# Semaphore counts and waits around the gate and head transfers of the attention loop, with some waits dropped there and in the convolution loop

A Trainium2 kernel in raw Bass, reviewed for correctness before it was run.

## The reference

~~~python
import math
import jax
import jax.numpy as jnp
from jax import lax
import numpy as np
import jax, jax.numpy as jnp
D_MODEL = 1024
BATCH = 1
SEQ = 1024
DEPTH = 1
D_MIX = D_MODEL
D_CONV = D_MIX // 2
CONV_GROUPS = 8
D_GLA = D_MIX - D_CONV
GLA_HEADS = 4
HEAD_V = D_GLA // GLA_HEADS
HEAD_K = HEAD_V // 2
D_GLA_K = GLA_HEADS * HEAD_K
GATE_RANK = 16
GATE_NORMALIZER = 16.0
CHUNK = 64
D_FF = 2816
CONV_WIDTH = 3
EPS = 1e-6
SPLIT_SIZES = (D_CONV, D_CONV, D_CONV,
               D_GLA_K, D_GLA_K, D_GLA, D_GLA,
               GATE_RANK, GATE_RANK)
D_IN = sum(SPLIT_SIZES)
def rmsnorm(x, g):
    xf = x.astype(jnp.float32)
    y = xf * lax.rsqrt(jnp.mean(xf * xf, axis=-1, keepdims=True) + EPS)
    return (y * g.astype(jnp.float32)).astype(x.dtype)
def dwconv3(x, w):
    xp = jnp.pad(x, ((0, 0), (1, 1), (0, 0)))
    return w[0] * xp[:, :-2] + w[1] * xp[:, 1:-1] + w[2] * xp[:, 2:]
def split_cols(p):
    idx, acc = [], 0
    for s in SPLIT_SIZES[:-1]:
        acc += s
        idx.append(acc)
    return jnp.split(p, idx, axis=-1)
def gla_chunked(q, k, v, log_a):
    b_, h_, L, dk = q.shape
    dv = v.shape[-1]
    n = L // CHUNK
    q = q.reshape(b_, h_, n, CHUNK, dk)
    k = k.reshape(b_, h_, n, CHUNK, dk)
    v = v.reshape(b_, h_, n, CHUNK, dv)
    cum = jnp.cumsum(log_a.reshape(b_, h_, n, CHUNK, dk), axis=3)
    cum_last = cum[:, :, :, -1:, :]
    q_in = q * jnp.exp(cum)
    k_in = k * jnp.exp(-cum)
    k_out = k * jnp.exp(cum_last - cum)
    mask = jnp.tril(jnp.ones((CHUNK, CHUNK), dtype=bool))
    scores = jnp.einsum('bhnid,bhnjd->bhnij', q_in, k_in)
    scores = jnp.where(mask, scores, 0.0)
    o_intra = jnp.einsum('bhnij,bhnje->bhnie', scores, v)
    kv = jnp.einsum('bhnjd,bhnje->bhnde', k_out, v)
    decay = jnp.exp(cum_last[:, :, :, 0, :])
    def step(state, inp):
        d_n, kv_n = inp
        return d_n[..., None] * state + kv_n, state
    _, s_prev = lax.scan(step, jnp.zeros((b_, h_, dk, dv), jnp.float32),
                         (jnp.moveaxis(decay, 2, 0), jnp.moveaxis(kv, 2, 0)))
    s_prev = jnp.moveaxis(s_prev, 0, 2)
    o_inter = jnp.einsum('bhnid,bhnde->bhnie', q_in, s_prev)
    return (o_intra + o_inter).reshape(b_, h_, L, dv)
def to_heads(t, d_head):
    b_, L, _ = t.shape
    return t.reshape(b_, L, -1, d_head).transpose(0, 2, 1, 3)
def gate_log_decay(lr, w_up, bias):
    pre = (lr @ w_up + bias).astype(jnp.float32)
    return jax.nn.log_sigmoid(pre) / GATE_NORMALIZER
def mixer(h, w_in, conv_a, gate_up_fwd, gate_bias_fwd, gate_up_bwd, gate_bias_bwd,
          gla_head_norm, w_out):
    p = h @ w_in
    gb, gc, gv, q, k, v, go, lr_f, lr_b = split_cols(p)
    y_a = gb * dwconv3(gc * gv, conv_a)
    la_f = gate_log_decay(lr_f, gate_up_fwd, gate_bias_fwd)
    la_b = gate_log_decay(lr_b, gate_up_bwd, gate_bias_bwd)
    qh = to_heads(q, HEAD_K).astype(jnp.float32) * (HEAD_K ** -0.5)
    kh = to_heads(k, HEAD_K).astype(jnp.float32)
    vh = to_heads(v, HEAD_V).astype(jnp.float32)
    af = to_heads(la_f, HEAD_K)
    ab = to_heads(la_b, HEAD_K)
    flip = lambda t: jnp.flip(t, axis=2)
    o_f = gla_chunked(qh, kh, vh, af)
    o_b = flip(gla_chunked(flip(qh), flip(kh), flip(vh), flip(ab)))
    o = o_f + o_b
    o = o * lax.rsqrt(jnp.mean(o * o, axis=-1, keepdims=True) + EPS) * gla_head_norm.astype(jnp.float32)
    b_, _, L, _ = o.shape
    o = o.transpose(0, 2, 1, 3).reshape(b_, L, D_GLA).astype(h.dtype)
    y_b = jax.nn.silu(go) * o
    y = jnp.concatenate([y_a, y_b], axis=-1)
    return y @ w_out
def conv_mlp(h, w_up, conv_w, w_down):
    u = dwconv3(h @ w_up, conv_w)
    gate, val = jnp.split(u, 2, axis=-1)
    return (jax.nn.silu(gate) * val) @ w_down
def first_inputs(seed: int = 0) -> dict:
    key = jax.random.key(seed)
    ks = jax.random.split(key, 20)
    f32 = jnp.float32
    nrm = lambda k, shape, scale: jax.random.normal(k, shape, f32) * scale
    gain = lambda k, shape: 1.0 + 0.05 * jax.random.normal(k, shape, f32)
    return {
        "x": jax.random.normal(ks[0], (BATCH, SEQ, D_MODEL), f32),
        "norm_mix_pre": gain(ks[1], (DEPTH, D_MODEL)),
        "norm_mix_post": gain(ks[2], (DEPTH, D_MODEL)),
        "norm_ffn_pre": gain(ks[3], (DEPTH, D_MODEL)),
        "norm_ffn_post": gain(ks[4], (DEPTH, D_MODEL)),
        "w_in": nrm(ks[5], (DEPTH, D_MODEL, D_IN), D_MODEL ** -0.5),
        "conv_a": nrm(ks[6], (DEPTH, CONV_WIDTH, D_CONV), CONV_WIDTH ** -0.5),
        "gate_up_fwd": nrm(ks[7], (DEPTH, GATE_RANK, D_GLA_K), GATE_RANK ** -0.5),
        "gate_bias_fwd": nrm(ks[8], (DEPTH, D_GLA_K), 0.1),
        "gate_up_bwd": nrm(ks[9], (DEPTH, GATE_RANK, D_GLA_K), GATE_RANK ** -0.5),
        "gate_bias_bwd": nrm(ks[10], (DEPTH, D_GLA_K), 0.1),
        "gla_head_norm": gain(ks[11], (DEPTH, HEAD_V)),
        "w_out": nrm(ks[12], (DEPTH, D_MIX, D_MODEL), D_MIX ** -0.5),
        "w_up": nrm(ks[13], (DEPTH, D_MODEL, 2 * D_FF), D_MODEL ** -0.5),
        "conv_ffn": nrm(ks[14], (DEPTH, CONV_WIDTH, 2 * D_FF), CONV_WIDTH ** -0.5),
        "w_down": nrm(ks[15], (DEPTH, D_FF, D_MODEL), D_FF ** -0.5),
    }
def first_block(x, norm_mix_pre, norm_mix_post, norm_ffn_pre, norm_ffn_post, w_in, conv_a,
              gate_up_fwd, gate_bias_fwd, gate_up_bwd, gate_bias_bwd, gla_head_norm,
              w_out, w_up, conv_ffn, w_down):
    for l in range(DEPTH):
        h = rmsnorm(x, norm_mix_pre[l])
        y = mixer(h, w_in[l], conv_a[l], gate_up_fwd[l], gate_bias_fwd[l], gate_up_bwd[l],
                  gate_bias_bwd[l], gla_head_norm[l], w_out[l])
        x = x + rmsnorm(y, norm_mix_post[l])
        h = rmsnorm(x, norm_ffn_pre[l])
        y = conv_mlp(h, w_up[l], conv_ffn[l], w_down[l])
        x = x + rmsnorm(y, norm_ffn_post[l])
    return x
N_MIXERS = 2
RMS_EPS = 1e-6
MLA_HEADS = 8
QK_NOPE_DIM = 128
QK_ROPE_DIM = 64
V_HEAD_DIM = 128
Q_LORA_RANK = 384
KV_LORA_RANK = 256
ROPE_THETA = 10000.0
Q_BLOCK = 128
MLA_WIDTH = MLA_HEADS * V_HEAD_DIM
MLA_QK_DIM = QK_NOPE_DIM + QK_ROPE_DIM
MLA_IN_WIDTH = Q_LORA_RANK + KV_LORA_RANK + QK_ROPE_DIM + MLA_WIDTH
HYENA_WIDTH = D_MODEL
HYENA_ORDER = 2
SHORT_CONV = 3
POS_EMB_DIM = 33
POS_BANDS = (POS_EMB_DIM - 1) // 2
FILTER_HIDDEN = 64
N_DIRS = 2
DECAY_TARGET = 1e-2
FAST_DECAY_PCT = 0.3
SLOW_DECAY_PCT = 1.5
MIN_DECAY = math.log(DECAY_TARGET) / SLOW_DECAY_PCT
MAX_DECAY = math.log(DECAY_TARGET) / FAST_DECAY_PCT
FILTER_OUT_GAIN = 0.05
HYENA_IN_WIDTH = (HYENA_ORDER + 1) * HYENA_WIDTH + HYENA_WIDTH
def rms_norm(x, g):
    xf = x.astype(jnp.float32)
    y = xf * lax.rsqrt(jnp.mean(xf * xf, axis=-1, keepdims=True) + RMS_EPS)
    return (y * g.astype(jnp.float32)).astype(x.dtype)
def rope_tables(L):
    inv = 1.0 / (ROPE_THETA ** (jnp.arange(0, QK_ROPE_DIM, 2, dtype=jnp.float32) / QK_ROPE_DIM))
    ang = jnp.arange(L, dtype=jnp.float32)[:, None] * inv[None, :]
    return jnp.cos(ang), jnp.sin(ang)
def apply_rope(x, cos, sin):
    xf = x.astype(jnp.float32)
    x1, x2 = xf[..., :QK_ROPE_DIM // 2], xf[..., QK_ROPE_DIM // 2:]
    out = jnp.concatenate([x1 * cos - x2 * sin, x1 * sin + x2 * cos], axis=-1)
    return out.astype(x.dtype)
def mla_mixer(h, w_in, q_norm, w_uq, kv_norm, w_ukv, w_out):
    B, L, _ = h.shape
    proj = h @ w_in
    s1 = Q_LORA_RANK
    s2 = s1 + KV_LORA_RANK
    s3 = s2 + QK_ROPE_DIM
    c_q, c_kv, k_pe, gate = proj[..., :s1], proj[..., s1:s2], proj[..., s2:s3], proj[..., s3:]
    q = (rms_norm(c_q, q_norm) @ w_uq).reshape(B, L, MLA_HEADS, MLA_QK_DIM)
    q_nope, q_pe = q[..., :QK_NOPE_DIM], q[..., QK_NOPE_DIM:]
    kv = (rms_norm(c_kv, kv_norm) @ w_ukv).reshape(B, L, MLA_HEADS, QK_NOPE_DIM + V_HEAD_DIM)
    k_nope, v = kv[..., :QK_NOPE_DIM], kv[..., QK_NOPE_DIM:]
    cos, sin = rope_tables(L)
    q_pe = apply_rope(q_pe, cos[:, None, :], sin[:, None, :])
    k_pe = apply_rope(k_pe, cos, sin)
    scale = MLA_QK_DIM ** -0.5
    n_blk = L // Q_BLOCK
    def to_blocks(t):
        return jnp.moveaxis(t.reshape(B, n_blk, Q_BLOCK, *t.shape[2:]), 1, 0)
    def attend(blk):
        qn, qp = blk
        s = (jnp.einsum('bqhd,bkhd->bhqk', qn, k_nope)
             + jnp.einsum('bqhr,bkr->bhqk', qp, k_pe))
        p = jax.nn.softmax(s.astype(jnp.float32) * scale, axis=-1).astype(v.dtype)
        return jnp.einsum('bhqk,bkhd->bqhd', p, v)
    o = lax.map(attend, (to_blocks(q_nope), to_blocks(q_pe)))
    o = jnp.moveaxis(o, 0, 1).reshape(B, L, MLA_WIDTH)
    return (o * jax.nn.silu(gate)) @ w_out
def hyena_filters(L, w1, b1, w2, b2, w3, b3, w4, freq):
    f32 = jnp.float32
    t = jnp.linspace(0.0, 1.0, L, dtype=f32)[:, None]
    w = 2.0 * math.pi * jnp.arange(L, dtype=f32) / L
    bands = jnp.linspace(1e-4, POS_BANDS - 1, POS_BANDS, dtype=f32)
    fw = w[:, None] * bands[None, :]
    z = jnp.concatenate([t, jnp.cos(fw), -jnp.sin(fw)], axis=-1)
    fr = freq.astype(f32)
    a = jnp.sin(fr * (z @ w1.astype(f32) + b1.astype(f32)))
    a = jnp.sin(fr * (a @ w2.astype(f32) + b2.astype(f32)))
    a = jnp.sin(fr * (a @ w3.astype(f32) + b3.astype(f32)))
    hf = (a @ w4.astype(f32)).reshape(L, HYENA_ORDER, N_DIRS, HYENA_WIDTH)
    deltas = jnp.abs(jnp.linspace(MIN_DECAY, MAX_DECAY, HYENA_WIDTH, dtype=f32))
    decay = jnp.exp(-t * deltas[None, :])
    return hf * decay[:, None, None, :]
def two_sided_kernel(h_fwd, h_bwd):
    return jnp.concatenate([h_fwd, jnp.zeros_like(h_fwd[:1]), h_bwd[:0:-1]], axis=0)
def bidir_long_conv(u, k, bias):
    L = u.shape[1]
    uf = u.astype(jnp.float32)
    spec = jnp.fft.rfft(uf, n=2 * L, axis=1) * jnp.fft.rfft(k, n=2 * L, axis=0)[None]
    y = jnp.fft.irfft(spec, n=2 * L, axis=1)[:, :L]
    return (y + uf * bias.astype(jnp.float32)).astype(u.dtype)
def hyena_mixer(h, w_in, conv_w, conv_b, filt_w1, filt_b1, filt_w2, filt_b2,
                filt_w3, filt_b3, filt_w4, filt_freq, filt_bias, w_out):
    B, L, _ = h.shape
    proj = h @ w_in
    u, gate = proj[..., :(HYENA_ORDER + 1) * HYENA_WIDTH], proj[..., (HYENA_ORDER + 1) * HYENA_WIDTH:]
    pad = SHORT_CONV // 2
    up = jnp.pad(u, ((0, 0), (pad, pad), (0, 0)))
    u = conv_b + sum(up[:, j:j + L] * conv_w[j] for j in range(SHORT_CONV))
    x1 = u[..., :HYENA_WIDTH]
    x2 = u[..., HYENA_WIDTH:2 * HYENA_WIDTH]
    v = u[..., 2 * HYENA_WIDTH:]
    filt = hyena_filters(L, filt_w1, filt_b1, filt_w2, filt_b2, filt_w3, filt_b3, filt_w4, filt_freq)
    z = v
    for n, g_n in enumerate((x1, x2)):
        k = two_sided_kernel(filt[:, n, 0], filt[:, n, 1])
        z = g_n * bidir_long_conv(z, k, filt_bias[n])
    return (z * jax.nn.silu(gate)) @ w_out
def second_inputs(seed: int = 0) -> dict:
    key = jax.random.key(seed)
    ks = iter(jax.random.split(key, 32))
    f32 = jnp.float32
    def nrm(shape, scale):
        return jax.random.normal(next(ks), shape, f32) * scale
    def gain(n):
        return jnp.ones((n,), f32) + nrm((n,), 0.01)
    d = D_MODEL
    return {
        "x": nrm((BATCH, SEQ, d), 1.0),
        "l0_norm": gain(d),
        "l0_w_in": nrm((d, MLA_IN_WIDTH), d ** -0.5),
        "l0_q_norm": gain(Q_LORA_RANK),
        "l0_w_uq": nrm((Q_LORA_RANK, MLA_HEADS * MLA_QK_DIM), Q_LORA_RANK ** -0.5),
        "l0_kv_norm": gain(KV_LORA_RANK),
        "l0_w_ukv": nrm((KV_LORA_RANK, MLA_HEADS * (QK_NOPE_DIM + V_HEAD_DIM)), KV_LORA_RANK ** -0.5),
        "l0_w_out": nrm((MLA_WIDTH, d), MLA_WIDTH ** -0.5),
        "l1_norm": gain(d),
        "l1_w_in": nrm((d, HYENA_IN_WIDTH), d ** -0.5),
        "l1_conv_w": nrm((SHORT_CONV, (HYENA_ORDER + 1) * HYENA_WIDTH), SHORT_CONV ** -0.5),
        "l1_conv_b": nrm(((HYENA_ORDER + 1) * HYENA_WIDTH,), 0.02),
        "l1_filt_w1": nrm((POS_EMB_DIM, FILTER_HIDDEN), POS_EMB_DIM ** -0.5),
        "l1_filt_b1": nrm((FILTER_HIDDEN,), 0.1),
        "l1_filt_w2": nrm((FILTER_HIDDEN, FILTER_HIDDEN), FILTER_HIDDEN ** -0.5),
        "l1_filt_b2": nrm((FILTER_HIDDEN,), 0.1),
        "l1_filt_w3": nrm((FILTER_HIDDEN, FILTER_HIDDEN), FILTER_HIDDEN ** -0.5),
        "l1_filt_b3": nrm((FILTER_HIDDEN,), 0.1),
        "l1_filt_w4": nrm((FILTER_HIDDEN, HYENA_ORDER * N_DIRS * HYENA_WIDTH), FILTER_OUT_GAIN * FILTER_HIDDEN ** -0.5),
        "l1_filt_freq": jnp.ones((FILTER_HIDDEN,), f32) + nrm((FILTER_HIDDEN,), 0.1),
        "l1_filt_bias": nrm((HYENA_ORDER, HYENA_WIDTH), 0.2),
        "l1_w_out": nrm((HYENA_WIDTH, d), HYENA_WIDTH ** -0.5),
        "final_norm": gain(d),
    }
def second_block(x, l0_norm, l0_w_in, l0_q_norm, l0_w_uq, l0_kv_norm, l0_w_ukv, l0_w_out,
              l1_norm, l1_w_in, l1_conv_w, l1_conv_b, l1_filt_w1, l1_filt_b1, l1_filt_w2,
              l1_filt_b2, l1_filt_w3, l1_filt_b3, l1_filt_w4, l1_filt_freq, l1_filt_bias,
              l1_w_out, final_norm):
    mixers = (mla_mixer, hyena_mixer)
    layers = (
        (l0_norm, (l0_w_in, l0_q_norm, l0_w_uq, l0_kv_norm, l0_w_ukv, l0_w_out)),
        (l1_norm, (l1_w_in, l1_conv_w, l1_conv_b, l1_filt_w1, l1_filt_b1, l1_filt_w2, l1_filt_b2,
                   l1_filt_w3, l1_filt_b3, l1_filt_w4, l1_filt_freq, l1_filt_bias, l1_w_out)),
    )
    h = x
    for i in range(DEPTH):
        g, params = layers[i]
        h = h + mixers[i % N_MIXERS](rms_norm(h, g), *params)
    return rms_norm(h, final_norm)
def setup_inputs(seed=0):
    out = dict(first_inputs(seed))
    for name, value in second_inputs(seed + 1).items():
        if name != "x":
            out[name + "_2"] = value
    return out
def reference(
    x, norm_mix_pre, norm_mix_post, norm_ffn_pre, norm_ffn_post, w_in, conv_a, gate_up_fwd,
    gate_bias_fwd, gate_up_bwd, gate_bias_bwd, gla_head_norm, w_out, w_up, conv_ffn, w_down,
    l0_norm_2, l0_w_in_2, l0_q_norm_2, l0_w_uq_2, l0_kv_norm_2, l0_w_ukv_2, l0_w_out_2,
    l1_norm_2, l1_w_in_2, l1_conv_w_2, l1_conv_b_2, l1_filt_w1_2, l1_filt_b1_2, l1_filt_w2_2,
    l1_filt_b2_2, l1_filt_w3_2, l1_filt_b3_2, l1_filt_w4_2, l1_filt_freq_2, l1_filt_bias_2,
    l1_w_out_2, final_norm_2,
):
    x = first_block(
        x, norm_mix_pre, norm_mix_post, norm_ffn_pre, norm_ffn_post, w_in, conv_a, gate_up_fwd,
        gate_bias_fwd, gate_up_bwd, gate_bias_bwd, gla_head_norm, w_out, w_up, conv_ffn, w_down,
    )
    return second_block(
        x, l0_norm_2, l0_w_in_2, l0_q_norm_2, l0_w_uq_2, l0_kv_norm_2, l0_w_ukv_2, l0_w_out_2,
        l1_norm_2, l1_w_in_2, l1_conv_w_2, l1_conv_b_2, l1_filt_w1_2, l1_filt_b1_2,
        l1_filt_w2_2, l1_filt_b2_2, l1_filt_w3_2, l1_filt_b3_2, l1_filt_w4_2, l1_filt_freq_2,
        l1_filt_bias_2, l1_w_out_2, final_norm_2,
    )
_drawn_inputs = setup_inputs
def setup_inputs(seed=0):
    import zlib
    import numpy as np
    out = dict(_drawn_inputs(seed))
    spreads = {}
    factors = {'gate_bias_fwd': 4.613,
     'gate_bias_bwd': 4.299,
     'l0_norm_2': 8.0,
     'l0_q_norm_2': 8.0,
     'l0_kv_norm_2': 8.0,
     'final_norm_2': 5.9}
    for name, (base, spread) in spreads.items():
        noise = np.random.default_rng([zlib.crc32(name.encode()), seed]).standard_normal(out[name].shape)
        drawn = base * np.exp(spread * noise) if base else spread * noise
        out[name] = jnp.asarray(drawn.astype(out[name].dtype))
    for name, factor in factors.items():
        out[name] = (out[name] * factor).astype(out[name].dtype)
    return out
~~~

## The kernel before

This version passed the check below.

Parts that the change does not touch are left out, as marked.

~~~python
from contextlib import ExitStack
import concourse.bass as bass
from concourse import mybir
ACT = mybir.ActivationFunctionType
ALU = mybir.AluOpType
AX = mybir.AxisListType
F32 = mybir.dt.float32
F32R = mybir.dt.float32r
U8 = mybir.dt.uint8
P = 128
T = 1024
HT = 512
D = 1024
KT = D // P
TT = T // P
FF = 2816
FT = FF // P
HEADS = 4
CH = 64
NCH = T // CH
DMA = 16
EPS = 1e-6
MH = 8
ROPE = 64
QR, KVR = 384, 256
QT, KVT = QR // P, KVR // P
CT = QT + KVT
SOFT = (P + ROPE) ** -0.5
RING = 3
STG = 2
U_CONV = 13
U_OUT = 25
U_FF = 33
U_LOOP = U_FF + 4
U_L0 = 99
U_ATT = 113
U_LAST = 123
NU = 131
C_PRE, C_POST, C_FPRE, C_FPOST, C_L0, C_FIN = (KT * n for n in range(6))
C_CN = 6 * KT
C_HN = C_CN + CT
C_BIAS = C_HN + 1
C_CA = C_BIAS + HEADS
C_CF = C_CA + 12
NC = C_CF + 6 * FT
def block_kernel(nc, xT, w_units, cols, w_gate, cos_t, sin_t, ident_t, mask_t, outT):
    ctx = ExitStack()
    with ctx:
        def sem(name):
            return ctx.enter_context(nc.semaphore(name))
        def sb(name, shape, dt=F32):
            return ctx.enter_context(nc.sbuf_tensor(name, shape, dt))
        def over(*tensors):
            with ExitStack() as s:
                return [s.enter_context(nc.sbuf_tensor(*t)) for t in tensors]
        mix = nc.dram_tensor("mix", (12 * P, T), F32, kind="Internal").ap()
        resid1 = nc.dram_tensor("resid1", (KT, P, T), F32, kind="Internal").ap()
        resid2 = nc.dram_tensor("resid2", (KT, P, T), F32, kind="Internal").ap()
        gates = nc.dram_tensor("gates", (MH, P, T), F32, kind="Internal").ap()
        heads = nc.dram_tensor("heads", (MH, P, T), F32, kind="Internal").ap()
        col = sb("col", [P, NC])
        idn = sb("idn", [P, P])
        ones = sb("ones", [P, P])
        epsc = sb("epsc", [P, 1])
        mask = sb("mask", [P, 2, HT], U8)
        wstage = sb("wstage", [P, STG, 8, P])
        wh = sb("wh", [P, RING, 8, P], F32R)
        wl = sb("wl", [P, RING, 8, P], F32R)
        rstd = sb("rstd", [P, T])
        root = sb("root", [P, T])
        sq = sb("sq", [P, 2, T])
        stat = sb("stat", [P, 8, 4])
        xin, = over(("xin", [P, KT, T], F32))
        spill, sgo, gc, gb, conv, prod = over(
            ("spill", [P, 3, T], F32), ("sgo", [P, T], F32), ("gc", [P, T], F32), ("gb", [P, T], F32),
            ("conv", [P, T], F32), ("prod", [P, T + 2], F32))
        qd, kd, vt, _s, scf, scb, ty, qk1 = over(
            ("qd", [P, T], F32), ("kd", [P, T], F32), ("vt", [P, T], F32), ("pad1", [P, T], F32),
            ("scf", [P, HT], F32), ("scb", [P, HT], F32), ("ty", [P, T], F32), ("qk1", [P, 2, T], F32))
        yo, = over(("yo", [P, KT, T], F32))
        ch, gspill = over(("ch", [P, CT, T], F32R), ("gspill", [P, 3, T], F32))
        _c, qnh, qnl, qps = over(("pad2", [P, CT, T], F32), ("qnh", [P, 2, HT], F32R),
                                 ("qnl", [P, 2, HT], F32R), ("qps", [P, 2, HT], F32R))
        sb("region1", [P, 8 * T + 8])
        hh, hl = over(("hh", [P, KT, T], F32R), ("hl", [P, KT, T], F32R))
        ybh, ybl, e1, e2, e3, qk0, ko, kot, vv = over(
            ("ybh", [P, 4, T], F32R), ("ybl", [P, 4, T], F32R), ("e1", [P, T], F32), ("e2", [P, T], F32),
            ("e3", [P, T], F32), ("qk0", [P, 2, T], F32), ("ko", [P, T], F32), ("kot", [P, T], F32),
            ("vv", [P, T], F32))
        vh, vl, pth, ptl = over(
            ("vh", [P, TT, HT], F32R), ("vl", [P, TT, HT], F32R), ("pth", [P, TT, HT], F32R),
            ("ptl", [P, TT, HT], F32R))
        oh, ol = over(("oh", [P, KT, T], F32R), ("ol", [P, KT, T], F32R))
        sb("region2", [P, 16 * T])
        yah, yal, cum, m01, lr, wg = over(
            ("yah", [P, 4, T], F32R), ("yal", [P, 4, T], F32R), ("cum", [P, HEADS, T], F32),
# ... lines 97 to 106 left out
        _a, _b, _d, knh, knl, pp, vch, vcl = over(
            ("pad6", [P, 4, T], F32), ("pad7", [P, CT, T], F32), ("pad8", [P, 4], F32), ("knh", [P, T], F32R),
            ("knl", [P, T], F32R), ("pp", [P, 2, T], F32), ("vch", [P, TT, P], F32R), ("vcl", [P, TT, P], F32R))
        sb("region3", [P, 15 * T + 8])
        psum = ctx.enter_context(nc.psum_tensor("psum", [P, 8, HT], F32))
        def bank(n):
# ... lines 113 to 128 left out
        prod_ready, conv_mid, conv_sum = sem("prod_ready"), sem("conv_mid"), sem("conv_sum")
        ya_hi, ya_lo = sem("ya_hi"), sem("ya_lo")
        q_in, k_in, v_in, g_in = sem("q_in"), sem("k_in"), sem("v_in"), sem("g_in")
        exp_qk, to_last, exp_last, prep_done = sem("exp_qk"), sem("to_last"), sem("exp_last"), sem("prep_done")
# ... lines 133 to 150 left out
        s_inv, p_ready, t_done, pt_hi, pt_lo = sem("s_inv"), sem("p_ready"), sem("t_done"), sem("pt_hi"), sem("pt_lo")
        pv_done, og_ready, gate_in, head_out = sem("pv_done"), sem("og_ready"), sem("gate_in"), sem("head_out")
        o_in, oh_ready, ol_ready = [sem("o_in0"), sem("o_in1")], sem("oh_ready"), sem("ol_ready")
        fsq_ready, facc_step, fin_ready, out_done = sem("fsq_ready"), sem("facc_step"), sem("fin_ready"), sem("out_done")
        block = ctx.enter_context(nc.Block())
        @block.sync
        def _(sync):
            def load(u, s, reuse):
                if reuse is not None:
                    sync.wait_ge(w_split, reuse)
                sync.dma_start(wstage[:, s], w_units[u]).then_inc(w_loaded[s], DMA)
            for u in range(STG):
                load(u, u, None)
            main = (U_ATT - STG) // STG
            with sync.Fori(0, main) as i:
# ... lines 166 to 170 left out
        def _(pool):
            pool.memset(ones[:, :], 1.0)
            pool.memset(epsc[:, :], EPS).then_inc(ones_set, 1)
            pool.memset(m01[:, :], 1.0).then_inc(m01_set, 1)
            pool.wait_ge(m01_set, 1)
# ... lines 176 to 180 left out
            def split(u, s, slot_, loaded, used):
                pool.wait_ge(w_loaded[s], loaded)
                if used is not None:
                    pool.wait_ge(unit_done, used)
                pool.tensor_tensor(wh[:, slot_], wstage[:, s], ones[:, :].unsqueeze(1).to_broadcast([P, 8, P]),
# ... lines 186 to 189 left out
            for u in range(6):
                split(u, u % STG, u % RING, DMA * (u // STG + 1), u - RING + 1 if u >= RING else None)
            main = U_ATT // 6
            with pool.Fori(1, main) as i:
# ... lines 194 to 198 left out
            for u in range(U_ATT, U_LAST):
                split(u, u % STG, 1 if (u - U_ATT) % 5 == 0 else 0, DMA * (u // STG + 1), u)
            for u in range(U_LAST, NU):
                split(u, u % STG, u % RING, DMA * (u // STG + 1), max(U_LAST, u - RING + 1))
        @block.tensor
        def _(pe):
            SPLIT = ((wh, 0), (wh, 1), (wl, 0))
# ... lines 206 to 229 left out
            H = (hh, hl)
# ... lines 231 to 233 left out
            def spilled_units(i):
                for j in range(3):
                    pe.wait_ge(w_split, i * 3 + (j + 2))
                    if isinstance(i, int):
                        if j == 2:
                            pe.wait_ge(evac, 1)
                    else:
                        pe.wait_ge(evac, i * 3 + (j - 1))
                    unit(slot((1 + j) % 3), (1 + j) % 3, H)
# ... lines 243 to 257 left out
            for h in range(HEADS):
                qi, ki = ((qk0, qk1)[h % 2][:, n, :] for n in range(2))
                pe.wait_ge(prep_done, h + 1)
                if h == 0:
                    pe.wait_ge(evac, 29)
                else:
                    pe.wait_ge(yb_lo, h)
                for n in range(TT):
# ... lines 266 to 305 left out
            Y = [((yah, yal), k) for k in range(4)] + [((ybh, ybl), k) for k in range(4)]
            def out_unit(m, wslot, pslot):
                pe.wait_ge(w_split, m + (U_OUT + 1))
                if not isinstance(m, int):
                    pe.wait_ge(evac, m + 27)
                for k, (x, xk) in enumerate(Y):
                    if isinstance(m, int) and m == 0:
                        if k == 0:
                            pe.wait_ge(ya_lo, 4)
                        if k >= 4:
                            pe.wait_ge(yb_lo, k - 3)
# ... lines 317 to 335 left out
            def down(base, buf, groups, wslot=(U_LOOP + 4) % RING):
                pe.wait_ge(w_split, base + 2)
                pe.wait_ge(a_lo, groups * 2 + 2)
                for m in range(KT):
                    if not isinstance(groups, int) or groups or m >= 2:
                        pe.wait_ge(down_evac, groups * KT + (m - 1))
                    for kk in range(2):
                        mm = products(slot(2 + m % 2), (wslot + kk) % RING, m, (ah, al), 2 * buf + kk,
                                      kk == 0, kk == 1)
                    if m < KT - 1:
                        mm.then_inc(down_done, 1)
                    else:
                        mm.then_inc(unit_done, 2)
            def ff_group(i, d, first):
# ... lines 350 to 398 left out
            def attend(g, hd):
                def scores(n):
                    q = slice(n * P, (n + 1) * P)
                    pe.wait_ge(s_exp, hd * 8 + (4 * g + n - 1)) if ready(g, n) else None
                    for half in range(2):
                        t = slice(half * HT, half * HT + HT)
# ... lines 405 to 410 left out
                        pe.wait_ge(pt_lo, hd * 8 + (4 * g + n))
                    for k in range(TT):
                        mm = pe.transpose(slot(2)[:, k * P:(k + 1) * P], pp[:, n % 2, k * P:(k + 1) * P], idn[:, :])
                    mm.then_inc(t_done, 1)
                def ready(g, n):
                    return g > 0 or n >= 2
                pe.wait_ge(qn_lo, hd * 2 + (g + 1))
                pe.wait_ge(qp_lo, hd * 2 + (g + 1))
                scores(0)
                scores(1)
                if g == 0:
                    t = slice(HT, T)
                    project(bank(7), 0, range(QT), t).then_inc(qn_done, 1)
                    pe.wait_ge(qn_lo, hd * 2 + 2)
                    project(bank(7), QT, range(QT), t).then_inc(qp_done, 1)
                for n in range(2, 4):
                    turn(n - 2)
                    scores(n)
                turn(2)
                turn(3)
                pe.wait_ge(pt_lo, hd * 8 + (4 * g + 4))
                pe.wait_ge(vc_ready, hd + 1)
                if g:
                    pe.wait_ge(og_ready, hd * 2 + g)
                for k in range(TT):
                    for m, (w, x) in enumerate(((vch, pth), (vch, ptl), (vcl, pth))):
                        mm = pe.matmul(bank(6), w[:, k, :], x[:, k, :], start=k == 0 and m == 0,
                                       stop=k == TT - 1 and m == 2)
                mm.then_inc(pv_done, 1)
            with pe.Fori(0, 2) as part:
                pe.wait_ge(w_split, part * 5 + (U_ATT + 1))
                for n in range(TT):
                    if n >= 4:
                        pe.wait_ge(v_lo, part * 8 + (n - 3))
                    tok = slice(n * P, (n + 1) * P)
                    for k in range(KVT):
                        for m, (x, w) in enumerate(((ch, wh), (cl, wh), (ch, wl))):
                            mm = pe.matmul(bank(n % 4), x[:, QT + k, tok], w[:, 1, 4 * k:4 * k + 4, :],
                                           start=k == 0 and m == 0, stop=k == KVT - 1 and m == 2)
                    if n < TT - 1:
                        mm.then_inc(v_done, 1)
                    else:
                        mm.then_inc(unit_done, 1)
                with pe.Fori(0, 4) as h4:
                    hd = part * 4 + h4
                    pe.wait_ge(w_split, part * 5 + h4 + (U_ATT + 2))
                    pe.wait_ge(v_lo, part * 8 + 8)
                    for half in range(2):
                        t = slice(half * HT, half * HT + HT)
                        project(bank(half), 2 * QT, (QT, QT + 1), t).then_inc(k_done, 1)
                    t = slice(0, HT)
                    project(bank(2), 0, range(QT), t).then_inc(qn_done, 1)
                    project(bank(3), QT, range(QT), t).then_inc(qp_done, 1)
                    pe.wait_ge(k_lo, hd * 2 + 2)
                    attend(0, hd)
                    attend(1, hd)
                    pe.wait_ge(og_ready, hd * 2 + 2)
                    pe.matmul(bank(7)[:, 0:P], idn[:, :], ones[:, :], start=True, stop=True).then_inc(unit_done, 1)
            for m in range(KT):
                pe.wait_ge(w_split, U_LAST + m + 1)
                if m >= 3:
                    pe.wait_ge(evac, 51 + m - 2)
                for k in range(KT):
                    if m == 0:
                        pe.wait_ge(ol_ready, k + 1)
                    mm = products(slot(m % 3), (U_LAST + m) % RING, k, (oh, ol), k, k == 0, k == KT - 1)
                mm.then_inc(unit_done, 1)
            pe.wait_ge(facc_step, KT)
            sums(slot(3), root[:, :]).then_inc(sum_done, 1)
        @block.scalar
        def _(act):
            act.dma_start(col[:, :], cols).then_inc(const_in, DMA)
            for k in range(KT):
                act.dma_start(xin[:, k, :], xT[k]).then_inc(x_in[k], DMA)
            act.dma_start(wg[:, :, :], w_gate).then_inc(const_in, DMA)
            act.dma_start(idn[:, :], ident_t).then_inc(const_in, DMA)
            act.dma_start(rstd[:, 0:2 * P], mask_t).then_inc(const_in, DMA)
            def high_and_square(src, gain, n, k):
                act.activation(hh[:, k, :], src, ACT.Copy, scale=col[:, gain + k:gain + k + 1]).then_inc(h_hi, 1)
                if n * KT + k >= 2:
                    act.wait_ge(sq_used, n * KT + k - 1)
                act.activation(sq[:, k % 2, :], src, ACT.Square).then_inc(sq_ready, 1)
            def take_root(out, src, count, done, signal):
                act.activation(out, src, ACT.Sqrt, bias=epsc[:, :], scale=1.0 / count).then_inc(signal, 1)
            act.wait_ge(const_in, 4 * DMA)
            for k in range(KT):
# ... lines 497 to 499 left out
            act.wait_ge(ones_set, 1)
            take_root(root[:, :], slot(3), D, None, root_ready)
            def spills(i):
                for j in range(3):
# ... lines 504 to 515 left out
                    act.wait_ge(la_ready, g)
                act.activation(root[:, :], z, ACT.Abs).then_inc(gate_fn, 1)
                act.wait_ge(gate_fn, 3 * g + 1)
                act.activation(root[:, :], root[:, :], ACT.Exp, scale=-1.0).then_inc(gate_fn, 1)
                act.wait_ge(gate_fn, 3 * g + 2)
                act.activation(root[:, :], root[:, :], ACT.Ln, bias=1.0).then_inc(gate_fn, 1)
            def load_qk(h):
                for way in range(2):
                    rows = slice(CH * way, CH * way + CH)
                    for dst, base, s in ((qd, 0, q_in), (kd, 2, k_in)):
                        r = (base + h // 2) * 3 * P + h % 2 * CH
                        act.dma_start(dst[rows, :], mix[r:r + CH, :]).then_inc(s, DMA)
            def load_v(h):
                act.dma_start(vt[:, :], mix[(3 * h + 1) * P:(3 * h + 2) * P, :]).then_inc(v_in, DMA)
            def load_go(h):
                act.dma_start(sgo[:, :], mix[(3 * h + 2) * P:(3 * h + 3) * P, :]).then_inc(g_in, DMA)
            for s in spilled:
                act.wait_ge(s, 4 * DMA)
            load_qk(0)
            load_v(0)
            load_go(0)
            with act.Fori(0, 4) as j:
                act.wait_ge(prod_ready, j + 1)
                act.wait_ge(ya_lo, j)
                act.activation(conv[:, :], prod[:, 1:T + 1], ACT.Copy,
                               scale=col[:, bass.ds(j * 3 + (C_CA + 1), 1)]).then_inc(conv_mid, 1)
                act.wait_ge(conv_sum, j * 3 + 3)
                act.activation(yah[:, j, :], conv[:, :], ACT.Copy).then_inc(ya_hi, 1)
            def decays(h):
                act.wait_ge(cum_ready, 2 * h + 2)
                if h:
                    act.wait_ge(prep_done, h)
                else:
                    act.wait_ge(unit_done, U_OUT)
                c = cum[:, h, :]
                act.activation(e1[:, :], c, ACT.Exp, scale=1 / 16)
                act.activation(e2[:, :], c, ACT.Exp, scale=-1 / 16).then_inc(exp_qk, 1)
                last = c.rearrange("p (n c) -> p n c", c=CH)
                act.activation(dec[0:CH, h % 2, :], last[0:CH, :, CH - 1], ACT.Exp, scale=1 / 16)
                act.activation(dec[CH:P, h % 2, :], last[CH:P, :, 0], ACT.Exp, scale=1 / 16)
                act.wait_ge(to_last, h + 1)
                act.activation(e3[:, :], e3[:, :], ACT.Exp, scale=1 / 16).then_inc(exp_last, 1)
            decays(0)
            for h in range(HEADS):
                act.wait_ge(kt_done, h + 1)
                if h:
                    act.wait_ge(kv_done, h)
                act.activation(kot[:, :], slot(0), ACT.Copy).then_inc(kot_ready, 1)
                act.wait_ge(vt_done, h + 1)
                if h:
                    act.wait_ge(o_done, h)
                act.activation(vv[:, :], slot(1), ACT.Copy).then_inc(vv_ready, 1)
                if h + 1 < HEADS:
                    act.wait_ge(prep_done, h + 1)
# ... lines 570 to 574 left out
                act.wait_ge(osum_done, h + 1)
                take_root(root[:, :], slot(2), P, None, oroot)
                act.wait_ge(o_norm, 3 * h + 3)
                act.activation(ybh[:, h, :], ty[:, :], ACT.Copy).then_inc(yb_hi, 1)
                if h + 1 < HEADS:
                    load_go(h + 1)
            for k in range(2):
                act.dma_start(xr[:, k, :], xT[k]).then_inc(xr_in[k], DMA)
            def out_tile(m, b):
                act.wait_ge(unit_done, m + (U_OUT + 1))
                act.activation(yo[:, m, :], slot((b + 1) % 3), ACT.Copy)
                if not isinstance(m, int) or m >= 2:
                    act.wait_ge(acc_step, m - 1)
                act.activation(sq[:, b % 2, :], slot((b + 1) % 3), ACT.Square).then_inc(evac, 1)
# ... lines 589 to 591 left out
            act.wait_ge(sum_done, 1)
            take_root(root[:, :], slot(3), D, None, root_ready)
            def residual(n, gain, source, dest):
                for k in range(KT):
# ... lines 596 to 600 left out
                act.wait_ge(sq_used, (n + 1) * KT)
                take_root(root[:, :], slot(3), D, None, root_ready)
            residual(1, C_FPRE, xT, resid1)
            def ff_pair(p, b, first):
                for s in range(2):
                    act.wait_ge(up_evac, p * 2 + (s + 1))
                    if not first:
                        act.wait_ge(a_lo if s else a_mul, p)
                    act.activation(cc[:, s, :], uu[:, s, 1:T + 1], ACT.Copy,
                                   scale=col[:, bass.ds(p * 6 + (C_CF + 3 * s + 1), 1)]).then_inc(tap_mid, 1)
                    if s == 0:
                        act.wait_ge(tap_sum, p * 4 + 2)
                        act.activation(cc[:, 0, :], cc[:, 0, :], ACT.Silu).then_inc(act_silu, 1)
                act.wait_ge(a_mul, p + 1)
                act.activation(ah[:, b, :], cc[:, 1, :], ACT.Copy).then_inc(a_hi, 1)
            ff_pair(0, 0, True)
            ff_pair(1, 1, False)
# ... lines 618 to 635 left out
            act.wait_ge(sum_done, 2)
            take_root(root[:, :], slot(3), D, None, root_ready)
            act.dma_start(cost[:, :], cos_t).then_inc(rope_in, DMA)
            act.dma_start(sint[:, :], sin_t).then_inc(rope_in, DMA)
            residual(2, C_L0, resid1, resid2)
            act.wait_ge(kp_sum, 1)
            act.activation(kph[:, :], root[:, :], ACT.Copy).then_inc(kp_hi, 1)
            for n in range(CT):
                act.wait_ge(evac, 39 + n)
# ... lines 645 to 647 left out
            def gate_tile(m, r):
                act.wait_ge(evac, m + 44)
                act.activation(gspill[:, r, :], gspill[:, r, :], ACT.Silu).then_inc(gate_silu, 1)
                act.wait_ge(gate_silu, m + 1)
                act.dma_start(gates[m], gspill[:, r, :]).then_inc(gate_out[r], DMA)
            for n in range(2):
                act.wait_ge(csum_done, n + 1)
                act.wait_ge(kp_lo, 1)
                if n:
                    act.wait_ge(c_norm, QT)
                take_root(root[:, :], slot(3), (QR, KVR)[n], None, c_root)
                for k in (range(QT), range(QT, CT))[n]:
                    act.wait_ge(c_norm, k + 1)
                    if k == 0:
                        act.wait_ge(res_out, 2 * KT * DMA)
                    act.activation(ch[:, k, :], cq[:, k, :], ACT.Copy).then_inc(c_hi, 1)
            for m in range(KT):
                gate_tile(m, m % 3)
            for j, s in enumerate(gate_out):
                act.wait_ge(s, (3, 3, 2)[j] * DMA)
            def high(dst, src, done, count, signal):
                act.wait_ge(done, count)
                act.activation(dst, src, ACT.Copy).then_inc(signal, 1)
            def softmax_half(g, hd):
                for n in range(4):
                    c = hd * 8 + (4 * g + n)
                    b = n % 2
                    act.wait_ge(s_bias, c + 1)
                    if g or n >= 2:
                        act.wait_ge(t_done, c - 1)
                    act.activation(pp[:, b, :], slot(b), ACT.Exp, bias=stat[:, b, 1:2], scale=SOFT,
                                   accum_out=stat[:, b, 2:3]).then_inc(s_exp, 1)
                    if g == 0 and n == 1:
                        high(qnh[:, 1, :], bank(7), qn_done, hd * 2 + 2, qn_hi)
                        act.wait_ge(qp_sum, hd * 2 + 2)
                        act.activation(qps[:, 1, :], sq[:, 0, 0:HT], ACT.Copy).then_inc(qp_hi, 1)
                    if n >= 1:
                        turned(c - 1, n - 1, g)
                turned(hd * 8 + (4 * g + 3), 3, g)
            def turned(c, n, g):
                if n == 0:
                    if g:
                        act.wait_ge(pv_done, (c - 4) // 8 * 2 + 1 if isinstance(c, int) else pv_before[0])
                    else:
                        act.wait_ge(pv_done, pv_before[0])
                act.wait_ge(t_done, c + 1)
                act.activation(pth[:, :, n * P:(n + 1) * P], slot(2).rearrange("p (k q) -> p k q", k=TT),
                               ACT.Copy).then_inc(pt_hi, 1)
            pv_before = [None]
            with act.Fori(0, 2) as part:
                for n in range(TT):
                    if n < TT - 1:
                        act.wait_ge(v_done, part * 7 + (n + 1))
                    else:
                        act.wait_ge(unit_done, part * 5 + (U_ATT + 1))
                    act.activation(vh[:, n, :], bank(n % 4), ACT.Copy).then_inc(v_hi, 1)
                with act.Fori(0, 4) as h4:
                    hd = part * 4 + h4
                    for half in range(2):
                        t = slice(half * HT, half * HT + HT)
                        high(knh[:, t], bank(half), k_done, hd * 2 + (half + 1), k_hi)
                    high(qnh[:, 0, :], bank(2), qn_done, hd * 2 + 1, qn_hi)
                    act.wait_ge(qp_sum, hd * 2 + 1)
                    act.activation(qps[:, 0, :], sq[:, 0, 0:HT], ACT.Copy).then_inc(qp_hi, 1)
                    for g in range(2):
                        pv_before[0] = hd * 2 + g
                        act.wait_ge(og_ready, hd * 2 + g)
                        t = slice(g * HT, g * HT + HT)
                        act.dma_start(rstd[:, 0:HT], gates[hd, :, t]).then_inc(gate_in, DMA)
                        softmax_half(g, hd)
                        act.wait_ge(og_ready, hd * 2 + (g + 1))
                        act.dma_start(heads[hd, :, t], rstd[:, HT:T]).then_inc(head_out, DMA)
            act.wait_ge(head_out, 2 * MH * DMA)
            for k in range(2):
                act.dma_start(xr[:, k, :], resid2[k]).then_inc(xr_in[k], DMA)
            for k in range(2):
                act.dma_start(sq[:, k, :], heads[k]).then_inc(o_in[k], DMA)
            act.wait_ge(pv_done, 2 * MH)
            for k in range(KT):
                act.wait_ge(o_in[k % 2], DMA * (k // 2 + 1))
                act.activation(oh[:, k, :], sq[:, k % 2, :], ACT.Copy).then_inc(oh_ready, 1)
                act.wait_ge(ol_ready, k + 1)
                if k + 2 < KT:
                    act.dma_start(sq[:, k % 2, :], heads[k + 2]).then_inc(o_in[k % 2], DMA)
            for m in range(KT):
                act.wait_ge(evac, 52 + m)
                if m + 2 < KT:
                    act.dma_start(xr[:, m % 2, :], resid2[m + 2]).then_inc(xr_in[m % 2], DMA)
                if m >= 2:
                    act.wait_ge(facc_step, m - 1)
                act.activation(sq[:, m % 2, :], yo[:, m, :], ACT.Square).then_inc(fsq_ready, 1)
            act.wait_ge(sum_done, 3)
            take_root(root[:, :], slot(3), D, None, root_ready)
            for k in range(KT):
                act.wait_ge(fin_ready, k + 1)
                act.dma_start(outT[k], yo[:, k, :]).then_inc(out_done, DMA)
            act.wait_ge(out_done, KT * DMA)
        @block.vector
        def _(dve):
# ... lines 747 to 769 left out
            def spills(i):
                for j in range(3):
                    dve.wait_ge(unit_done, i * 3 + (j + 2))
                    if not isinstance(i, int):
                        dve.wait_ge(spilled[j], i * DMA)
                    scaled(spill[:, j, :], slot((1 + j) % 3), evac)
# ... lines 776 to 779 left out
            for g in range(HEADS):
                z = sq[:, g % 2, :]
                dve.wait_ge(gate_done, g + 1)
                dve.tensor_scalar(z, slot((13 + g) % 3), col[:, C_BIAS + g:C_BIAS + g + 1], None,
                                  ALU.add).then_inc(evac, 1)
                dve.wait_ge(gate_fn, 3 * g + 3)
# ... lines 786 to 792 left out
            with dve.Fori(0, 4) as j:
# ... lines 794 to 812 left out
                dve.wait_ge(ya_hi, j + 1)
                dve.tensor_tensor(yal[:, j, :], conv[:, :], f32(yah[:, j, :]), ALU.subtract).then_inc(ya_lo, 1)
            dve.memset(scf[:, :], 0.0)
            dve.memset(scb[:, :], 0.0)
# ... lines 817 to 872 left out
            def add_squares(out, src, m, signal, count):
                if m == 0:
                    dve.tensor_copy(out, src).then_inc(signal, 1)
                else:
                    dve.wait_ge(signal, count)
                    dve.tensor_tensor(out, out, src, ALU.add).then_inc(signal, 1)
# ... lines 879 to 921 left out
            def down(base, groups):
                for m in range(KT):
                    if m < KT - 1:
                        dve.wait_ge(down_done, groups * 7 + (m + 1))
                    else:
                        dve.wait_ge(unit_done, base + 2)
                    dve.tensor_tensor(yo[:, m, :], yo[:, m, :], slot(2 + m % 2), ALU.add).then_inc(down_evac, 1)
# ... lines 929 to 937 left out
            for m in range(KT):
                dve.wait_ge(fsq_ready, m + 1)
                if m:
                    add_squares(root[:, :], sq[:, m % 2, :], m, acc_step, KT + m)
                else:
                    dve.tensor_copy(root[:, :], sq[:, 0, :]).then_inc(acc_step, 1)
            inverse(4)
# ... lines 945 to 957 left out
            dve.wait_ge(evac, 38)
            rotate(acc[:, :], None, cost[:, :], sint[:, :], root[:, :], sq[:, 0, :], rope_part, kp_sum, 2)
            dve.wait_ge(kp_hi, 1)
            dve.tensor_tensor(kpl[:, :], root[:, :], f32(kph[:, :]), ALU.subtract).then_inc(kp_lo, 1)
            dve.wait_ge(kp_lo, 1)
            for n in range(CT):
# ... lines 964 to 966 left out
                if n in (0, QT):
                    if n:
                        dve.wait_ge(csum_done, 1)
                    dve.tensor_copy(acc[:, :], sq[:, n % 2, :]).then_inc(cacc_step, 1)
                else:
                    dve.wait_ge(cacc_step, n)
                    dve.tensor_tensor(acc[:, :], acc[:, :], sq[:, n % 2, :], ALU.add).then_inc(cacc_step, 1)
# ... lines 974 to 994 left out
            def rotated(g, hd, bk, t):
                c = hd * 2 + (g + 1)
                dve.wait_ge(qp_done, c)
                rotate(bank(bk), None, cost[:, t], sint[:, t], sq[:, 0, 0:HT], sq[:, 1, 0:HT], qp_part,
                       qp_sum, hd * 4 + (2 * g + 2))
                dve.wait_ge(qp_hi, c)
                dve.tensor_tensor(qps[CH:P, g, :], sq[CH:P, 0, 0:HT], f32(qps[CH:P, g, :]),
                                  ALU.subtract).then_inc(qp_lo, 1)
            def attend(g, hd):
                def turned(n):
                    low(ptl[:, :, n * P:(n + 1) * P], slot(2).rearrange("p (k q) -> p k q", k=TT),
                        pth[:, :, n * P:(n + 1) * P], hd * 8 + (4 * g + n + 1), pt_hi, pt_lo)
                for n in range(4):
                    c = hd * 8 + (4 * g + n)
                    b = n % 2
                    dve.wait_ge(s_done, c + 1)
                    dve.reduce_max(stat[:, b, 0:1], slot(b), AX.X).then_inc(s_max, 1)
                    dve.wait_ge(s_max, c + 1)
                    dve.tensor_scalar(stat[:, b, 1:2], stat[:, b, 0:1], -SOFT, None, ALU.mult).then_inc(s_bias, 1)
                    if n == 1 and g == 0:
                        low(qnl[:, 1, :], bank(7), qnh[:, 1, :], hd * 2 + 2, qn_hi, qn_lo)
                        rotated(1, hd, 7, slice(HT, T))
                    if n >= 1:
                        pass
                    dve.wait_ge(s_exp, c + 1)
                    dve.reciprocal(stat[:, b, 3:4], stat[:, b, 2:3]).then_inc(s_inv, 1)
                    dve.wait_ge(s_inv, c + 1)
                    dve.tensor_scalar(pp[:, b, :], pp[:, b, :], stat[:, b, 3:4], None, ALU.mult).then_inc(p_ready, 1)
                    if n >= 1:
                        turned(n - 1)
                turned(3)
                dve.wait_ge(pv_done, hd * 2 + (g + 1))
                dve.wait_ge(gate_in, hd * (2 * DMA) + DMA * (g + 1))
                if g:
                    dve.wait_ge(head_out, hd * (2 * DMA) + DMA)
                else:
                    dve.wait_ge(head_out, hd * (2 * DMA))
                dve.tensor_tensor(rstd[:, HT:T], bank(6), rstd[:, 0:HT], ALU.mult).then_inc(og_ready, 1)
            with dve.Fori(0, 2) as part:
                for n in range(TT):
                    low(vl[:, n, :], bank(n % 4), vh[:, n, :], part * 8 + (n + 1), v_hi, v_lo)
                with dve.Fori(0, 4) as h4:
                    hd = part * 4 + h4
                    dve.wait_ge(v_lo, part * 8 + 8)
                    dve.tensor_copy(vch[:, :, :], f32(vh[:, :, bass.ds(h4 * P, P)]))
                    dve.tensor_copy(vcl[:, :, :], f32(vl[:, :, bass.ds(h4 * P, P)])).then_inc(vc_ready, 1)
                    for half in range(2):
                        t = slice(half * HT, half * HT + HT)
                        low(knl[:, t], bank(half), knh[:, t], hd * 2 + (half + 1), k_hi, k_lo)
                    low(qnl[:, 0, :], bank(2), qnh[:, 0, :], hd * 2 + 1, qn_hi, qn_lo)
                    rotated(0, hd, 3, slice(0, HT))
                    attend(0, hd)
                    attend(1, hd)
            for k in range(KT):
                low(ol[:, k, :], sq[:, k % 2, :], oh[:, k, :], k + 1, oh_ready, ol_ready)
            for m in range(KT + 1):
                if m < KT:
                    dve.wait_ge(unit_done, U_LAST + m + 1)
                    dve.wait_ge(xr_in[m % 2], DMA * (8 + m // 2 + 1))
                    dve.tensor_tensor(yo[:, m, :], slot(m % 3), xr[:, m % 2, :], ALU.add).then_inc(evac, 1)
                if m:
                    dve.wait_ge(fsq_ready, KT + m)
# ... lines 1057 to 1061 left out
def _units(np, inputs):
# ... lines 1063 to 1092 left out
    g0 = QR + KVR + ROPE
    out += [up(w, r(g0 + P * n, g0 + P * n + P)) for n in range(MH)]
    uq, ukv = inputs["l0_w_uq_2"], inputs["l0_w_ukv_2"]
    for part in range(2):
        hs = range(4 * part, 4 * part + 4)
        out += [blocks([ukv[P * kk:P * kk + P, 256 * h + P:256 * h + 256] for kk in range(KVT) for h in hs])]
        for h in hs:
            nope = [uq[P * kk:P * kk + P, 192 * h:192 * h + P] for kk in range(QT)]
            rope = [np.tile(uq[P * kk:P * kk + P, 192 * h + P:192 * h + 192], (1, 2)) for kk in range(QT)]
# ... lines 1102 to 1122 left out
def _tables(np):
    inv = (1.0 / (np.float32(10000.0) ** (np.arange(0, ROPE, 2, dtype=np.float32) / np.float32(ROPE)))).astype(np.float32)
    ang = (np.arange(T, dtype=np.float32)[:, None] * inv[None, :]).astype(np.float32)
    c, s = np.cos(ang).T.astype(np.float32), np.sin(ang).T.astype(np.float32)
    i = np.arange(P)
    same = i[:, None] // CH == i[None, :] // CH
    fwd, bwd = same & (i[:, None] <= i[None, :]), same & (i[:, None] >= i[None, :])
    masks = np.concatenate([fwd, bwd], 1).astype(np.float32)
    return np.concatenate([c] * 4), np.concatenate([s, -s, s, -s]), np.eye(P, dtype=np.float32), masks
def kernel(**inputs):
# ... lines 1133 to 1146 left out
    args = {n: nc.dram_tensor(n, a.shape, mybir.dt.from_np(a.dtype), kind="ExternalInput").ap()
            for n, a in arrays.items()}
    out = nc.dram_tensor("outT", (KT, P, T), F32, kind="ExternalOutput").ap()
    block_kernel(nc, outT=out, **args)
    r = run_bass_kernel_spmd(nc, [arrays], core_ids=[0])
    got = np.asarray(r.results[0]["outT"])
    return np.ascontiguousarray(got.reshape(D, T).T)[None]
~~~

## The change

The change gives `og_ready` and `head_out` a starting increment, so that the first trip of the attention loop waits on a real event and both parities of `g` share one formula. The `og_ready` start comes from a DVE clear of `stat`, and the `head_out` start from a one-column ACT copy into a new tile `stat2`. Waits on these two semaphores move up by one step. Waits that other semaphores already imply are dropped: ACT's wait on `ya_lo` in the convolution loop and its waits on `pv_done` before writing `pth`.

~~~diff
--- before.py
+++ after.py
@@ -69,8 +69,9 @@
         rstd = sb("rstd", [P, T])
         root = sb("root", [P, T])
         sq = sb("sq", [P, 2, T])
         stat = sb("stat", [P, 8, 4])
+        stat2 = sb("stat2", [P, 1])
         xin, = over(("xin", [P, KT, T], F32))
         spill, sgo, gc, gb, conv, prod = over(
             ("spill", [P, 3, T], F32), ("sgo", [P, T], F32), ("gc", [P, T], F32), ("gb", [P, T], F32),
             ("conv", [P, T], F32), ("prod", [P, T + 2], F32))
@@ -430,9 +431,9 @@
                 turn(3)
                 pe.wait_ge(pt_lo, hd * 8 + (4 * g + 4))
                 pe.wait_ge(vc_ready, hd + 1)
                 if g:
-                    pe.wait_ge(og_ready, hd * 2 + g)
+                    pe.wait_ge(og_ready, hd * 2 + (g + 1))
                 for k in range(TT):
                     for m, (w, x) in enumerate(((vch, pth), (vch, ptl), (vcl, pth))):
                         mm = pe.matmul(bank(6), w[:, k, :], x[:, k, :], start=k == 0 and m == 0,
                                        stop=k == TT - 1 and m == 2)
@@ -463,9 +464,9 @@
                     project(bank(3), QT, range(QT), t).then_inc(qp_done, 1)
                     pe.wait_ge(k_lo, hd * 2 + 2)
                     attend(0, hd)
                     attend(1, hd)
-                    pe.wait_ge(og_ready, hd * 2 + 2)
+                    pe.wait_ge(og_ready, hd * 2 + 3)
                     pe.matmul(bank(7)[:, 0:P], idn[:, :], ones[:, :], start=True, stop=True).then_inc(unit_done, 1)
             for m in range(KT):
                 pe.wait_ge(w_split, U_LAST + m + 1)
                 if m >= 3:
@@ -535,9 +536,8 @@
             load_v(0)
             load_go(0)
             with act.Fori(0, 4) as j:
                 act.wait_ge(prod_ready, j + 1)
-                act.wait_ge(ya_lo, j)
                 act.activation(conv[:, :], prod[:, 1:T + 1], ACT.Copy,
                                scale=col[:, bass.ds(j * 3 + (C_CA + 1), 1)]).then_inc(conv_mid, 1)
                 act.wait_ge(conv_sum, j * 3 + 3)
                 act.activation(yah[:, j, :], conv[:, :], ACT.Copy).then_inc(ya_hi, 1)
@@ -667,8 +667,9 @@
                 act.wait_ge(s, (3, 3, 2)[j] * DMA)
             def high(dst, src, done, count, signal):
                 act.wait_ge(done, count)
                 act.activation(dst, src, ACT.Copy).then_inc(signal, 1)
+            act.activation(stat2[:, :], epsc[:, :], ACT.Copy).then_inc(head_out, DMA)
             def softmax_half(g, hd):
                 for n in range(4):
                     c = hd * 8 + (4 * g + n)
                     b = n % 2
@@ -684,17 +685,11 @@
                     if n >= 1:
                         turned(c - 1, n - 1, g)
                 turned(hd * 8 + (4 * g + 3), 3, g)
             def turned(c, n, g):
-                if n == 0:
-                    if g:
-                        act.wait_ge(pv_done, (c - 4) // 8 * 2 + 1 if isinstance(c, int) else pv_before[0])
-                    else:
-                        act.wait_ge(pv_done, pv_before[0])
                 act.wait_ge(t_done, c + 1)
                 act.activation(pth[:, :, n * P:(n + 1) * P], slot(2).rearrange("p (k q) -> p k q", k=TT),
                                ACT.Copy).then_inc(pt_hi, 1)
-            pv_before = [None]
             with act.Fori(0, 2) as part:
                 for n in range(TT):
                     if n < TT - 1:
                         act.wait_ge(v_done, part * 7 + (n + 1))
@@ -709,16 +704,15 @@
                     high(qnh[:, 0, :], bank(2), qn_done, hd * 2 + 1, qn_hi)
                     act.wait_ge(qp_sum, hd * 2 + 1)
                     act.activation(qps[:, 0, :], sq[:, 0, 0:HT], ACT.Copy).then_inc(qp_hi, 1)
                     for g in range(2):
-                        pv_before[0] = hd * 2 + g
-                        act.wait_ge(og_ready, hd * 2 + g)
+                        act.wait_ge(og_ready, hd * 2 + (g + 1))
                         t = slice(g * HT, g * HT + HT)
                         act.dma_start(rstd[:, 0:HT], gates[hd, :, t]).then_inc(gate_in, DMA)
                         softmax_half(g, hd)
-                        act.wait_ge(og_ready, hd * 2 + (g + 1))
+                        act.wait_ge(og_ready, hd * 2 + (g + 2))
                         act.dma_start(heads[hd, :, t], rstd[:, HT:T]).then_inc(head_out, DMA)
-            act.wait_ge(head_out, 2 * MH * DMA)
+            act.wait_ge(head_out, (2 * MH + 1) * DMA)
             for k in range(2):
                 act.dma_start(xr[:, k, :], resid2[k]).then_inc(xr_in[k], DMA)
             for k in range(2):
                 act.dma_start(sq[:, k, :], heads[k]).then_inc(o_in[k], DMA)
@@ -1024,13 +1018,11 @@
                         turned(n - 1)
                 turned(3)
                 dve.wait_ge(pv_done, hd * 2 + (g + 1))
                 dve.wait_ge(gate_in, hd * (2 * DMA) + DMA * (g + 1))
-                if g:
-                    dve.wait_ge(head_out, hd * (2 * DMA) + DMA)
-                else:
-                    dve.wait_ge(head_out, hd * (2 * DMA))
+                dve.wait_ge(head_out, hd * (2 * DMA) + DMA * (g + 1))
                 dve.tensor_tensor(rstd[:, HT:T], bank(6), rstd[:, 0:HT], ALU.mult).then_inc(og_ready, 1)
+            dve.memset(stat[:, :, :], 0.0).then_inc(og_ready, 1)
             with dve.Fori(0, 2) as part:
                 for n in range(TT):
                     low(vl[:, n, :], bank(n % 4), vh[:, n, :], part * 8 + (n + 1), v_hi, v_lo)
                 with dve.Fori(0, 4) as h4:
~~~

## The check

The check is the build for the chip, then a run in the instruction-level simulator with its race detector on. The run must end, and the outputs must be finite and agree with the reference within bounds. The ways it can end:

A. it passes
B. a data race: two accesses to the same memory (SBUF, PSUM or DRAM) that nothing orders, a PSUM bank conflict among them
C. a semaphore race: a wait that different increments can meet, or an increment or clear that is not ordered with a wait and can change what the wait sees
D. deadlock or hang: instructions wait on each other for ever, whether the build finds the cycle, the simulator stops, or the run times out
E. NaN or inf turns up in an output or on the way
F. wrong values: finite, but they differ from the reference by more than the check allows
G. a read of memory that was never written or still holds another tile's data, or an access out of bounds
H. the build refuses the kernel: no space, an operand or instruction that the hardware rules do not allow, or a check of the builder such as low-precision accumulation
I. the chip stops the program with an error

## The review, before the run

**`og_ready` counts.** The memset adds 1, then each (hd, g) adds 1 through the `rstd[:, HT:T]` product.
- After (hd, g) the value is 2hd+g+2.
- ACT's opening wait `hd * 2 + (g + 1)` means all earlier products are done. Its closing wait `hd * 2 + (g + 2)` means this one is done.
- PE's wait for g=1 is 2hd+2, so the g=0 product has read `bank(6)` before PE overwrites it.
- The end-of-head wait 2hd+3 covers both products and protects `bank(6)` for the next head.
- For hd=7 the last wait is 17, against 1+16 increments. Every visible wait moved by exactly one.

**`head_out` counts.** The ACT copy adds 16 and each of 16 DMAs adds 16, giving 272. The final wait is `(2 * MH + 1) * DMA` = 272.
- DVE waits for 32hd+16(g+1): the copy plus the 2hd+g earlier stores. That protects `rstd[:, HT:T]` from being overwritten during a store.
- Only the copy can meet the first wait of 16. The first store is issued after `og_ready` reaches 2, which DVE raises after that wait.
- The same argument holds on each later trip: store (hd, g) starts only after the DVE wait that precedes it. No wait can be met by two different sets of increments.

**Progress at the start.** The ACT copy stands before the part loop, after waits on earlier work only. The DVE memset stands before its part loop and waits for nothing. ACT's first wait of 1 and DVE's first wait of 16 are each fed by an instruction that does not depend on the other, so there is no cycle.

**Dropped `pv_done` waits (`pth` reuse).** PE reads `pth` in the PV products and raises `pv_done`. DVE waits for `hd * 2 + (g + 1)` before raising `og_ready`. ACT waits for `og_ready` at 2hd+g+1 before `softmax_half`. So ACT's first `pth` write of (hd, g) follows PV number 2hd+g through DVE. The wait of `2 * MH` before `oh` reuses the region remains.

**Dropped `ya_lo` wait (`conv` reuse).** This deserves the most care, because part of the DVE loop is not shown.
- ACT overwrites `conv` in trip j, while DVE's trip j-1 read it in `dve.tensor_tensor(yal[:, j, :], conv[:, :], ...)`.
- The remaining order is `act.wait_ge(prod_ready, j + 1)`. Trip j's `prod` is evidently made by DVE inside the same loop, so its increment follows the trip j-1 `yal` instruction in DVE order.
- A later DVE increment already stands for earlier DVE instructions here: the `vch` copy carries no increment, and `vc_ready` on the `vcl` copy releases both to PE.
- PE still waits for `ya_lo` at 4 before it uses `yal`.

**`stat` clear.** DVE clears it before any softmax trip. The first `reduce_max` needs `s_done`, which needs `qn_lo` from a later DVE instruction, so the clear is complete. ACT's `accum_out` follows `s_bias`. The clear cannot erase a live value.

**`stat2` copy.** `epsc` was written by Pool, and ACT already waited on `ones_set`. `stat2` has its own allocation and no reader.

**Space.** The resident buffers and three regions total about 211.9 kB per partition, against about 208 KiB usable, the figure that the Trainium skill's SBUF page gives. One more column fits even when padded. All overlays of each region shift together.

**Mixed increments.** The Trainium skill's DMA page advises dedicating a semaphore to DMA and having it at zero at first DMA use. `head_out` now takes a compute increment first, so it stands at 16. The simulator may object, but the value remains a multiple of 16 and the order is fixed. Compute increments above 1 already appear in `mm.then_inc(unit_done, 2)`.

**Numerics.** No arithmetic that feeds the output changes.

The least trusted places are the `conv` reuse resting on `prod_ready`, and the mixed use of `head_out`.

Chances: A 82%, B 6%, C 5%, D 2%, E 0.5%, F 1%, G 1%, H 2%, I 0.5%.
Forecast: A

## The result

The version passed the check.

## Which parts matter

Each of these was run through the same check:

- the change without its part at lines 434 to 467 (from `pe.wait_ge(og_ready, hd * 2 + g)`) of the kernel before: passed the check
- the change without its part at lines 539 to 671 (from `act.wait_ge(ya_lo, j)`) of the kernel before: deadlocked ("DeadlockException: Deadlock detected! / simulate(): machine quiescent with 8 timeline(s) still parked — deadlock: /   core 0 I-256: parked on SemWait { wait: SyncWait { sync_type: semaphore, id: 104, ant_name: Some("unit_done"), wait_mode: sem_ge_imm, wait_value: Some(115), wait_reg: None }, receive_overhead_ns: 35 }")
- the change without its part at lines 718 to 1033 (from `act.wait_ge(og_ready, hd * 2 + (g + 1))`) of the kernel before: deadlocked ("DeadlockException: Deadlock detected! / simulate(): machine quiescent with 27 timeline(s) still parked — deadlock: /   core 0 I-256: parked on SemWait { wait: SyncWait { sync_type: semaphore, id: 104, ant_name: Some("unit_done"), wait_mode: sem_ge_imm, wait_value: Some(115), wait_reg: None }, receive_overhead_ns: 35 }")

## Why

**The two starting increments.** Both are needed by the raised waits, and the two runs that each lost one, along with the other lines of its part, deadlocked.

Without the part from `act.wait_ge(ya_lo, j)`, the ACT copy that adds 16 to `head_out` is missing. In hd 0, g 0, DVE reaches `dve.wait_ge(head_out, hd * (2 * DMA) + DMA * (g + 1))` and needs 16; its product, which raises `og_ready` from 1 to 2, comes after that wait. ACT stands at `act.wait_ge(og_ready, hd * 2 + (g + 2))`, which needs 2, and the first store that could raise `head_out` comes after it. Each waits for the other.

Without the part from `act.wait_ge(og_ready, hd * 2 + (g + 1))`, the DVE memset and its increment are missing. That part begins at ACT's closing wait, so the raised opening wait stays and needs 1 on the first trip. ACT's gate load and all the softmax exponentials come after that wait. DVE needs `s_exp` at 1 in its first softmax step, well before any product that could raise `og_ready`.

Both messages print a wait for `unit_done` at 115. That fits Pool's split of unit 115: the value-projection unit brings the count to 114 and the end of head 0 brings it to 115. On this reading Pool is a bystander.

**Counts.** After (hd, g), `og_ready` is 2hd + g + 2, and ACT's closing wait asks for exactly that. Left at the old value beside the memset, it would be met before the product, and the store could read `rstd[:, HT:T]` too early (not run alone).

DVE's `head_out` wait covers the copy and all 2hd + g earlier stores. Store (hd, g) is issued only after that product, so only one set of increments can meet the wait. The old formula beside the copy would be one store short (not run alone). The final wait is 16 + 16 · 16 = 272.

**PE's raised waits.** With these left at the old values the version still passed. The printed code explains it: before writing `bank(6)`, PE waits for `pt_lo` at `hd * 8 + (4 * g + 4)`. DVE raises that in `turned(3)` of the same (hd, g), after the previous product in its own order. ACT's opening wait, which asks for the previous product before the exponentials that lead to this `pt_lo`, gives the same order through semaphores. So `bank(6)` was already protected. `bank(7)` at the end of a head is covered too, since its DVE readers sit in `attend(0, hd)`.

**Dropped `pv_done` waits.** ACT's opening wait asks for the memset and 2hd + g products. Each product followed `dve.wait_ge(pv_done, hd * 2 + (g + 1))`, so the PV matmuls that read `pth` are finished. From the second trip on, the previous closing wait on ACT asks for the same value.

**Dropped `ya_lo` wait.** ACT's write to `conv` must follow DVE's `yal` subtraction of the previous trip. What remains is `act.wait_ge(prod_ready, j + 1)`. It gives that order if DVE raises `prod_ready` after that subtraction; the DVE lines are left out above. The full version passed with the race detector on.

**Not settled.** The run that restored the `ya_lo` wait also lost the copy and deadlocked, so it says nothing about `conv`. Restoring the `pv_done` waits and undoing the raised opening wait were not run. Whether the clear of `stat` matters beyond its increment was not run either.

## On a chip

The Trainium skill's DMA page asks for a dedicated semaphore that is 0 at its first DMA use, yet `head_out` stands at 16 from an ACT copy when the first store uses it. The simulator's pass does not show what a chip does with that; no chip run is shown.

## The review in hindsight

The forecast of A was right. The deciding step was the pair of counts with the progress check: "each fed by an instruction that does not depend on the other, so there is no cycle." The two deadlocks show that removing either seed closes a cycle.

One gap, not an error: for the safety of `bank(6)` the review names only PE's raised waits ("so the g=0 product has read `bank(6)` before PE overwrites it", "protects `bank(6)` for the next head"). The run with those waits at their old values passed. `pe.wait_ge(pt_lo, hd * 8 + (4 * g + 4))`, printed just above the raised wait, already orders the bank through DVE's program order. The statements about the counts were true, but raising those waits was not what the pass rested on.

The `conv` argument was marked as resting on lines that are not shown, which was fair. The worry about the mixed use of `head_out` raised no objection in the simulator.

## What to carry to other kernels

When a semaphore gets a starting increment, treat that increment and every shifted wait as one edit: here, leaving out either seed while some raised waits stayed gave a deadlock. Trace the first trip of each engine in code order and name the instruction that feeds each first wait. Before crediting a wait with protecting a buffer, look for another wait already on the path: PE's old, lower `og_ready` waits also passed, because `pt_lo` orders the bank. A deadlock message may print a bystander, so work back to the engines that wait for each other.
